# A change to a kernel

A Trainium2 kernel in raw Bass. Each change is traced through the code before it is run; then its result is given, and at the end why.

## The inputs

From the reference program:

~~~python
D_MODEL = 2048
BATCH = 1
SEQ = 256
DEPTH = 2
N_A = DEPTH // 2
N_B = DEPTH - N_A
DIFF_HEADS = 16
DIFF_HEAD_DIM = D_MODEL // DIFF_HEADS // 2
DIFF_V_DIM = 2 * DIFF_HEAD_DIM
SB_HEADS = 16
SB_HEAD_DIM = D_MODEL // SB_HEADS
D_FF = -(-8 * D_MODEL // (3 * 256)) * 256
N_BUCKETS = 32
MAX_DISTANCE = 128
Q_BLOCK = 128
RMS_EPS = 1e-5
kernel_name = "yoco_diff_stickbreaking_trunk"
_drawn_inputs = setup_inputs
def setup_inputs(seed: int = 0) -> dict:
    key = jax.random.key(seed)
    ks = jax.random.split(key, 20)
    D, F = D_MODEL, D_FF
    f32 = jnp.float32
    def w(k, shape, fan_in):
        return jax.random.normal(k, shape, f32) * (fan_in ** -0.5)
    def gain(k, shape):
        return 1.0 + 0.02 * jax.random.normal(k, shape, f32)
    return {
        "x": jax.random.normal(ks[0], (BATCH, SEQ, D), f32),
        "rel_bias": 0.5 * jax.random.normal(ks[1], (N_BUCKETS, DIFF_HEADS), f32),
        "attn_norm_g": gain(ks[2], (DEPTH, D)),
        "ffn_norm_g": gain(ks[3], (DEPTH, D)),
        "diff_w_qkv": w(ks[4], (N_A, D, 3 * D), D),
        "diff_w_o": w(ks[5], (N_A, D, D), D),
        "diff_lambda_q1": 0.1 * jax.random.normal(ks[6], (N_A, DIFF_HEAD_DIM), f32),
        "diff_lambda_k1": 0.1 * jax.random.normal(ks[7], (N_A, DIFF_HEAD_DIM), f32),
        "diff_lambda_q2": 0.1 * jax.random.normal(ks[8], (N_A, DIFF_HEAD_DIM), f32),
        "diff_lambda_k2": 0.1 * jax.random.normal(ks[9], (N_A, DIFF_HEAD_DIM), f32),
        "diff_subln_g": gain(ks[10], (N_A, DIFF_V_DIM)),
        "kv_norm_g": gain(ks[11], (D,)),
        "sb_w_kv": w(ks[12], (D, 2 * D), D),
        "sb_w_q": w(ks[13], (N_B, D, D), D),
        "sb_w_o": w(ks[14], (N_B, D, D), D),
        "ffn_w_gate": w(ks[15], (DEPTH, D, F), D),
        "ffn_w_up": w(ks[16], (DEPTH, D, F), D),
        "ffn_w_down": w(ks[17], (DEPTH, F, D), F),
        "final_norm_g": gain(ks[18], (D,)),
    }
def setup_inputs(seed=0):
    import zlib
    import numpy as np
    out = dict(_drawn_inputs(seed))
    spreads = {}
    factors = {'ffn_norm_g': 3.427,
     'diff_lambda_q1': 2.866,
     'diff_lambda_k2': 8.0,
     'diff_subln_g': 3.328,
     'kv_norm_g': 18.65,
     'final_norm_g': 8.072}
    for name, (base, spread) in spreads.items():
        noise = np.random.default_rng([zlib.crc32(name.encode()), seed]).standard_normal(out[name].shape)
        drawn = base * np.exp(spread * noise) if base else spread * noise
        out[name] = __import__('jax').numpy.asarray(drawn.astype(out[name].dtype))
    for name, factor in factors.items():
        out[name] = (out[name] * factor).astype(out[name].dtype)
    return out
~~~

## The kernel

This version passes the check below. Parts that the changes do not touch are left out, as marked.

~~~python
from collections import namedtuple
from contextlib import ExitStack
import numpy as np
import concourse.bass as bass
from concourse import mybir
F32 = mybir.dt.float32
F32R = mybir.dt.float32r
ALU = mybir.AluOpType
ACT = mybir.ActivationFunctionType
P = 128
D = 2048
S = 256
DEPTH = 2
HEADS = 16
HALF_DIM = 64
D_FF = 5632
EPS = 1e-5
LAMBDA_INIT = 0.2
N_BUCKETS, MAX_DISTANCE = 32, 128
MASKED = -1e30
LN_EXP = "natural_log_exp_and_others"
XT = D // P
CHUNKS = (16, 16, 12)
assert sum(CHUNKS) * P == D_FF
FULL, SHORT = 16, 12
HEAD_UNITS = 3 * HEADS
O_BASE = HEAD_UNITS
# ... lines 28 to 35 left out
FULL_PER_LAYER = UNITS_PER_LAYER - XT
SLOTS = 4
TOK = S // P
Unit = namedtuple("Unit", "n slot lap")
def unit(base, per_group, g, off):
    return Unit(base + per_group * g + off, off % SLOTS,
                base // SLOTS + per_group // SLOTS * g + off // SLOTS)
def wait(eng, sem, value):
    if not (isinstance(value, int) and value <= 0):
        eng.wait_ge(sem, value)
def stand_alone(eng):
    eng.nop(nofuse=True)
def for_groups(eng, n, body, peel_first=False, peel_last=False):
    lo, hi = (1 if peel_first else 0), (n - 1 if peel_last else n)
    if peel_first:
        body(0)
    if hi > lo:
        with eng.Fori(lo, hi) as g:
            body(g)
    if peel_last:
        body(n - 1)
# ... lines 57 to 59 left out
X_HEADS = [0, 0]
# ... lines 61 to 63 left out
for _l in range(DEPTH):
    _x += HEADS
    X_HEADS[_l] = _x
    _x += XT
    X_O[_l] = _x
    for _i, _c in enumerate(CHUNKS):
        _x += _c
        X_ACT[_l][_i] = _x
# ... lines 72 to 77 stand in the diff
    ctx = ExitStack()
    with ctx:
        def sb(name, shape, dt=F32):
            return ctx.enter_context(nc.sbuf_tensor(name, shape, dt))
        def sem(name):
            return ctx.enter_context(nc.semaphore(name))
        raw = sb("raw", [P, SLOTS, FULL * P])
        w_hi = sb("w_hi", [P, 4, FULL * P // 2], F32R)
        w_lo = sb("w_lo", [P, 4, FULL * P // 2], F32R)
        xa = sb("xa", [P, XT, 2 * S], F32R)
        xb = sb("xb", [P, XT, 2 * S], F32R)
        xc = sb("xc", [P, XT, 2 * S], F32R)
        h = sb("h", [P, XT, S])
        tmp = sb("tmp", [P, 2, S])
# ... lines 92 to 97 stand in the diff
        ones = sb("ones", [P, P])
        neg_tri = sb("neg_tri", [P, P])
        neg_ones = sb("neg_ones", [P, P])
        gain = sb("gain", [P, N_GAINS])
        gain_sub = sb("gain_sub", [P, 1])
        eps = sb("eps", [P, 1])
        lam_in = sb("lam_in", [P, 4, HALF_DIM])
        lam_s = sb("lam_s", [P, 8])
        bias = sb("bias", [P, 2, S])
# ... lines 107 to 123 left out
        bank = [ctx.enter_context(nc.psum_tensor(f"bank{i}", [P, 512], F32)) for i in range(SLOTS)]
        ps_s = [ctx.enter_context(nc.psum_tensor(f"ps_s{i}", [P, 512], F32)) for i in range(2)]
        ps_x = ctx.enter_context(nc.psum_tensor("ps_x", [P, 512], F32))
        ps_y = ctx.enter_context(nc.psum_tensor("ps_y", [P, 512], F32))
        all_banks = [bank[0], ps_y, ps_x] + ps_s + bank[1:]
        landed = [sem(f"landed{i}") for i in range(SLOTS)]
        x_landed = [sem(f"x_landed{i}") for i in range(4)]
        consts_landed = sem("consts_landed")
        rows_landed = sem("rows_landed")
# ... lines 133 to 144 stand in the diff
        tmp_ready = sem("tmp_ready")
        summed = sem("summed")
        took = sem("took")
        x_hi = sem("x_hi")
        x_lo = sem("x_lo")
        sq_ready = sem("sq_ready")
        ssq_added = sem("ssq_added")
# ... lines 152 to 157 stand in the diff
        exp_ready = sem("exp_ready")
        dve_chain = sem("dve_chain")
        bias_chain = sem("bias_chain")
# ... lines 161 to 171 left out
        o_normed = sem("o_normed")
        lam_sums = sem("lam_sums")
        lam_exps = sem("lam_exps")
# ... lines 175 to 181 stand in the diff
        stick_exp = sem("stick_exp")
        stick_masked = sem("stick_masked")
        silu_ready = sem("silu_ready")
# ... lines 185 to 191 left out
        def x_tile(buf, t):
            if isinstance(t, int):
                return buf[:, t, 0:S], buf[:, t, S:2 * S]
            return (buf[:, bass.ds(t, 1), 0:S].rearrange("p a s -> p (a s)"),
                    buf[:, bass.ds(t, 1), S:2 * S].rearrange("p a s -> p (a s)"))
        def h_tile(t):
            return h[:, t, :] if isinstance(t, int) else h[:, bass.ds(t, 1), :].rearrange("p a s -> p (a s)")
        def g_col(base, t):
            return gain[:, base + t:base + t + 1] if isinstance(t, int) else gain[:, bass.ds(base + t, 1)]
        def feeds(layer, section):
            if section == "o":
                return [(xa, G_FFN[layer])]
            return [(xa, G_ATTN[1]), (xb, G_KV)] if layer == 0 else []
        block = ctx.enter_context(nc.Block())
        @block.sync
        def _(sp):
            x_fourth = D // 4
            for c in range(4):
# ... lines 210 to 215 left out
                if c == 2:
                    sp.dma_start(raw[:, 0, :], w_full[0]).then_inc(landed[0], 16)
            sp.dma_start(sc[0:N_BUCKETS, 0, 0:HEADS], rel_bias).then_inc(rows_landed, 16)
            sp.dma_start(onehot, bucket_rows).then_inc(rows_landed, 16)
            def load(u, row, src):
                wait(sp, lo_ready, 2 * (u.n - SLOTS) + 2)
                width = FULL * P if src is w_full else SHORT * P
                sp.dma_start(raw[:, u.slot, 0:width], src[row]).then_inc(landed[u.slot], 16)
            def load_bias(head, b):
                wait(sp, max_ready, 2 * (head - 1))
                rows = bass.AP(tensor=bias_rows.tensor, offset=head * 3 * P, ap=[[1, P], [1, S]])
                sp.dma_start(bias[:, b, :], rows).then_inc(bias_landed[b], 16)
            def head_group(g):
                for j in range(4):
                    for r in range(3):
# ... lines 231 to 236 stand in the diff
                        sp.wait_ge(rows_copied, 1)
                        sp.dma_start(bias_rows, rows_sb).then_inc(rows_stored, 16)
                        sp.wait_ge(rows_stored, 16)
                    load_bias(4 * g + j, j % 2)
            for_groups(sp, HEADS // 4, head_group, peel_first=True)
# ... lines 242 to 252 left out
            for b in range(4):
                for t in range(TOK):
                    sp.wait_ge(y_copied, TOK * b + t + 1)
                    sp.dma_start(out[t * P:(t + 1) * P, b * 512:(b + 1) * 512],
                                 raw[:, t, b * 512:(b + 1) * 512]).then_inc(out_stored, 16)
            sp.wait_ge(out_stored, 16 * 4 * TOK)
        @block.tensor
        def _(pe):
            mm = nc.tensor.matmul
            def tile_products(b, u, i, kt, x_buf, n_half, first, last):
                s, o = i // n_half, i % n_half * P
                k = half(u, s)
                mm(bank[b][:, :], w_hi[:, k, o:o + P], x_buf[:, kt, :], start=first, stop=False)
# ... lines 266 to 272 stand in the diff
                    if per_tile:
                        pe.wait_ge(x_lo, x_count - per_tile * (n_tiles - 1 - kt))
                    elif kt == 0:
                        pe.wait_ge(x_lo, x_count - 1)
                    elif kt == n_tiles - 1:
                        pe.wait_ge(x_lo, x_count)
                    last = tile_products(u.slot, u, kt, kt, x_buf, pe_half, kt == 0, kt == n_tiles - 1)
# ... lines 280 to 286 stand in the diff
            def turn_v(i, layer):
                n = HEADS * layer + i
                pe.wait_ge(took, UNITS_PER_LAYER * layer + 3 * i + 3)
                if layer == 0:
                    wait(pe, o_copied, i)
                else:
                    wait(pe, x_lo, X_DOWN0 + i)
                for t in range(TOK):
                    last = nc.tensor.transpose(ps_y[:, t * P:(t + 1) * P], v_t[:, t * P:(t + 1) * P], ident[:, :])
                last.then_inc(v_turned, 1)
# ... lines 297 to 305 left out
            def attention0(r, i):
                new = not isinstance(i, int) or i < HEADS
                prev = not isinstance(i, int) or 1 <= i <= HEADS
                prev2 = not isinstance(i, int) or i >= 2
                if r == 0:
                    if prev:
                        turn_v(i - 1, 0)
                    if prev2:
                        pe.wait_ge(o_squared, i - 1)
                        wait(pe, a_copied, i - 1)
                        mm(ps_x[:, 0:S], ones[:, :], o_sq[:, :], start=True, stop=True).then_inc(o_ss, 1)
# ... lines 317 to 323 stand in the diff
                elif r == 2:
                    if prev:
# ... lines 326 to 331 stand in the diff
                            mm(ps_s[m][:, 0:P], q_t[rows, 0:P], k_t[rows, 0:P], start=True, stop=True)
                            last = mm(ps_s[m][:, P:3 * P], q_t[rows, P:S], k_t[rows, :], start=True, stop=True,
                                      skip_group_check=True)
                            last.then_inc(scores_full, 1)
            def attention1(r, i):
                new = not isinstance(i, int) or i < HEADS
                prev = not isinstance(i, int) or 1 <= i <= HEADS
# ... lines 339 to 356 left out
            for t in range(XT):
                if t % 4 == 0:
                    pe.wait_ge(x_landed[t // 4], 16)
                for k in range(TOK):
                    last = nc.tensor.transpose(all_banks[t // 2][:, (t % 2 * TOK + k) * P:(t % 2 * TOK + k + 1) * P],
# ... lines 362 to 368 left out
            for layer in range(DEPTH):
                base = layer * UNITS_PER_LAYER
                attention = attention0 if layer == 0 else attention1
                def head_group(g):
                    for j in range(4):
                        i = 4 * g + j
                        for r in range(3):
                            kv = layer == 1 and r > 0
                            first = isinstance(g, int) and j == 0 and r == 0
                            products(unit(base, 12, g, 3 * j + r), xb if kv else xa, FULL,
# ... lines 379 to 381 left out
                            attention(r, i)
                for_groups(pe, HEADS // 4, head_group, peel_first=True)
                heads_out = xb if layer == 0 else xc
                for a in range(4):
# ... lines 386 to 394 stand in the diff
                        for n in range(4):
                            if kt == 0:
                                pe.wait_ge(summed, u.n + n - SLOTS + 1)
# ... lines 398 to 405 stand in the diff
                with pe.Fori(1, XT // SLOTS) as g:
                    o_group(g)
                for c, tiles in enumerate(CHUNKS):
                    def gu_group(g):
                        for j in range(SLOTS):
                            first = c == 0 and isinstance(g, int) and j == 0
                            products(unit(base + GU_BASE[c], SLOTS, g, j), xa, FULL, X_O[layer], int(first))
# ... lines 413 to 420 left out
            for t in range(XT):
                b = t // 4 % 4
                pe.wait_ge(y_made, t + 1)
                for k in range(TOK):
                    dst = (bank + ps_s + [ps_x, ps_y])[4 * k + b]
                    if t % 4 == 0 and k == 1 and b == 2:
                        pe.wait_ge(rs_ready, 5)
                    last = nc.tensor.transpose(dst[:, t % 4 * P:(t % 4 + 1) * P], h[:, t, k * P:(k + 1) * P],
# ... lines 429 to 432 left out
        def _(act):
            f = nc.scalar.activation
            def split(u, tiles):
                w = tiles // 2 * P
                for s in range(2):
                    if s == 0:
                        act.wait_ge(landed[u.slot], 16 * u.lap + 16)
                    wait(act, used, 2 * u.n + s - 3)
                    f(w_hi[:, half(u, s), 0:w], raw[:, u.slot, s * w:(s + 1) * w], ACT.Copy).then_inc(hi_ready, 1)
            def read_out(u, full=None):
                act.wait_ge(used, 2 * u.n + 2 if full is None else full)
                wait(act, summed, u.n - 1)
                f(tmp[:, u.slot % 2, :], bank[u.slot][:, S:2 * S], ACT.Copy).then_inc(tmp_ready, 1)
            def feed(n, dst, count):
                for d, (buf, g) in enumerate(dst):
                    stand_alone(act)
                    f(x_tile(buf, n)[0], h_tile(n), ACT.Copy, scale=g_col(g, n)).then_inc(x_hi, 1)
            def square(n, done):
# ... lines 451 to 468 stand in the diff
                prev2 = not isinstance(i, int) or i >= 2
                if r == 0:
                    if prev:
                        act.wait_ge(v_turned, i)
                        wait(act, o_full, i - 1)
                        f(v_tok[:, :], ps_y[:, 0:S], ACT.Copy).then_inc(v_copied, 1)
                    if prev2:
                        act.wait_ge(o_ss, i - 1)
                        wait(act, o_normed, i - 2)
                        f(o_sq[:, :], ps_x[:, 0:S], ACT.Ln, bias=eps[:, 0:1], scale=1.0 / P).then_inc(o_ln, 1)
                        act.wait_ge(o_ln, i - 1)
                        f(o_rs[:, :], o_sq[:, :], ACT.Exp, scale=-0.5).then_inc(o_rs_ready, 1)
# ... lines 481 to 484 left out
                elif r == 2:
# ... lines 486 to 489 left out
                    if new:
                        for m in range(2):
                            act.wait_ge(max_ready, 2 * i + m + 1)
                            for q, cols in enumerate((slice(0, P), slice(P, 3 * P))):
                                c = 2 * m + q
                                last = f(sc[:, m, cols], sc[:, m, cols], ACT.Exp, bias=small[:, c:c + 1],
                                         accum_out=small[:, 4 + c:5 + c])
                            last.then_inc(exp_ready, 1)
            def attention1(r, i):
# ... lines 499 to 506 left out
                elif r == 2:
                    if prev:
                        act.wait_ge(o_full, HEADS + i)
                        stand_alone(act)
                        f(x_tile(xc, i - 1)[0], ps_y[:, 0:S], ACT.Copy).then_inc(x_hi, 1)
                    if new:
                        act.wait_ge(scores_full, 2 * HEADS + i + 1)
                        wait(act, cum_full, i)
                        f(sc[:, 1, :], ps_s[0][:, 0:3 * P], ACT.Abs).then_inc(sp_parts, 1)
                        act.wait_ge(sp_parts, 3 * i + 1)
                        f(sc[:, 1, :], sc[:, 1, :], ACT.Exp, scale=-1.0).then_inc(sp_parts, 1)
                        act.wait_ge(sp_parts, 3 * i + 2)
                        f(sc[:, 1, :], sc[:, 1, :], ACT.Ln, bias=1.0).then_inc(sp_parts, 1)
            nc.scalar.preload_act_table_set(LN_EXP)
            act.wait_ge(consts_landed, 32)
# ... lines 522 to 533 stand in the diff
                base = layer * UNITS_PER_LAYER
                attention = attention0 if layer == 0 else attention1
                if layer > 0:
                    nc.scalar.preload_act_table_set(LN_EXP)
                def head_group(g):
                    for j in range(4):
                        for r in range(3):
# ... lines 541 to 569 stand in the diff
                                      2 * layer + 1)
                for c, tiles in enumerate(CHUNKS):
                    last_chunk = c == len(CHUNKS) - 1
                    n_groups = 2 * tiles // SLOTS
                    pairs = base // UNITS_PER_LAYER * sum(CHUNKS) + sum(CHUNKS[:c])
                    def gu_group(g):
                        for j in range(SLOTS):
# ... lines 577 to 583 stand in the diff
                            pair = 2 * g + j // 2
                            if j % 2 == 0:
                                f(gate_silu[:, :], gate[:, :], ACT.Silu).then_inc(silu_ready, 1)
                            else:
                                stand_alone(act)
                                f(x_tile(xc, pair)[0], hidden[:, :], ACT.Copy).then_inc(x_hi, 1)
                    for_groups(act, n_groups, gu_group, peel_first=c == 0, peel_last=last_chunk)
                    norm = 2 * layer + 2 if last_chunk else None
                    n_down = XT // SLOTS
                    def down_group(g):
                        for j in range(SLOTS):
                            if not last_chunk:
                                nxt = FULL
                            elif last_two(g, n_down, j):
                                nxt = 0 if layer == DEPTH - 1 else FULL
                            else:
                                nxt = SHORT
                            residual_unit(unit(base + DOWN_BASE[c], SLOTS, g, j), SLOTS * g + j, nxt,
# ... lines 602 to 608 stand in the diff
                for k in range(TOK):
                    f(raw[:, k, b * 512:(b + 1) * 512], spare[4 * k + b][:, :], ACT.Copy).then_inc(y_copied, 1)
        @block.vector
        def _(dve):
            v = nc.vector
            def split(u, tiles):
                w = tiles // 2 * P
                for s in range(2):
                    dve.wait_ge(hi_ready, 2 * u.n + s + 1)
                    k = half(u, s)
                    v.tensor_tensor(w_lo[:, k, 0:w], raw[:, u.slot, s * w:(s + 1) * w],
                                    w_hi[:, k, 0:w].bitcast(F32), ALU.subtract).then_inc(lo_ready, 1)
            def read_out(u):
                dve.wait_ge(tmp_ready, u.n + 1)
# ... lines 623 to 628 stand in the diff
                    dve.wait_ge(x_hi, count + d + 1)
                    v.scalar_tensor_tensor(lo, h_tile(n), g_col(g, n), hi.bitcast(F32),
                                           ALU.mult, ALU.subtract).then_inc(x_lo, 1)
            def attention0(r, i, b=0, lap=0):
                new = not isinstance(i, int) or i < HEADS
                prev = not isinstance(i, int) or 1 <= i <= HEADS
                prev2 = not isinstance(i, int) or i >= 2
                if r == 0 and prev:
# ... lines 637 to 642 left out
                    for q, cols in enumerate((slice(0, P), slice(P, 3 * P))):
                        last = v.tensor_scalar(sc[:, 1, cols], sc[:, 1, cols], small[:, 12 + q:13 + q], None, ALU.mult)
                    last.then_inc(dve_chain, 1)
                    dve.wait_ge(dve_chain, 3 * (i - 1) + 3)
                    for q, cols in enumerate((slice(0, P), slice(P, 3 * P))):
                        last = v.scalar_tensor_tensor(sc[:, 0, cols], sc[:, 0, cols], small[:, 8 + q:9 + q],
                                                      sc[:, 1, cols], ALU.mult, ALU.add)
                    last.then_inc(a_ready, 1)
                elif r == 1:
# ... lines 652 to 655 left out
                    if prev2:
                        hi, lo = x_tile(xb, i - 2)
# ... lines 658 to 667 left out
            def biased_scores(i, b, lap):
# ... lines 669 to 672 left out
                for m in range(2):
# ... lines 674 to 677 left out
                    last = v.tensor_tensor_reduce(sc[:, m, P:3 * P], ps_s[m][:, P:3 * P], rev[:, :], 1.0, MASKED,
# ... lines 679 to 683 left out
            def attention1(r, i, b=0, lap=0):
                new = not isinstance(i, int) or i < HEADS
                prev = not isinstance(i, int) or 1 <= i <= HEADS
                if r == 2:
                    if prev:
                        hi, lo = x_tile(xc, i - 1)
                        dve.wait_ge(x_hi, X_DOWN0 + i)
                        v.tensor_tensor(lo, ps_y[:, 0:S], hi.bitcast(F32), ALU.subtract).then_inc(x_lo, 1)
                    if new:
                        dve.wait_ge(sp_parts, 3 * i + 3)
                        v.scalar_tensor_tensor(sc[:, 0, :], ps_s[0][:, 0:3 * P], 0.0, sc[:, 1, :],
                                               ALU.max, ALU.add).then_inc(sp_ready, 1)
            v.memset(sc[N_BUCKETS:N_BUCKETS + 1, 0, 0:HEADS], MASKED).then_inc(rel_made, 1)
            dve.wait_ge(consts_landed, 32)
# ... lines 698 to 713 stand in the diff
            v.tensor_tensor(lam_s[:, 4:5], lam_s[:, 3:4], lam_s[:, 2:3], ALU.subtract).then_inc(lam_made, 1)
            dve.wait_ge(lam_made, 1)
            v.tensor_scalar(lam_s[:, 5:6], lam_s[:, 4:5], -LAMBDA_INIT, None, ALU.add).then_inc(lam_made, 1)
            dve.wait_ge(lam_made, 2)
            dve.wait_ge(sub_made, 1)
            for layer in range(DEPTH):
                base = layer * UNITS_PER_LAYER
                attention = attention0 if layer == 0 else attention1
                def head_group(g):
# ... lines 723 to 747 stand in the diff
                                      X_HEADS[layer] + SLOTS * g + j)
                for c, tiles in enumerate(CHUNKS):
                    last_chunk = c == len(CHUNKS) - 1
                    n_groups = 2 * tiles // SLOTS
                    pairs = layer * sum(CHUNKS) + sum(CHUNKS[:c])
                    x_before = X_ACT[layer][c] - tiles
# ... lines 754 to 759 stand in the diff
                            if j % 2 == 1:
# ... lines 761 to 767 stand in the diff
                        for j in range(SLOTS):
                            if not last_chunk:
                                nxt = FULL
                            elif last_two(g, n_down, j):
                                nxt = 0 if layer == DEPTH - 1 else FULL
                            else:
                                nxt = SHORT
                            n = SLOTS * g + j
# ... lines 776 to 781 stand in the diff
                                       ALU.mult, ALU.mult).then_inc(y_made, 1)
        @block.gpsimd
        def _(pool):
            p = nc.gpsimd
# ... lines 786 to 799 stand in the diff
                p.tensor_tensor(ssq[:, :], ssq[:, :], sq[:, :], ALU.add).then_inc(ssq_added, 1)
# ... lines 801 to 809 stand in the diff
                    pool.wait_ge(o_rs_ready, i - 1)
                    p.tensor_tensor(o_rs[:, :], o_raw[:, :], o_rs[:, :], ALU.mult).then_inc(o_normed, 1)
            def diagonals(buf):
# ... lines 813 to 825 left out
            for layer in range(DEPTH):
                base = layer * UNITS_PER_LAYER
                attention = attention0 if layer == 0 else attention1
                def head_group(g):
                    for j in range(4):
                        i = 4 * g + j
                        for r in range(3):
# ... lines 833 to 841 left out
                            p.tensor_tensor((q_t, k_t, v_t)[r][:, :], total[:, u.slot % 2, :],
                                            (rs_q if r == 0 else rs)[:, :], ALU.mult).then_inc(took, 1)
                            attention(r, i)
                for_groups(pool, HEADS // 4, head_group, peel_first=True)
                for r in range(3):
                    attention(r, HEADS)
                if layer == 0:
                    attention(0, HEADS + 1)
                def residual_unit(u, n, count):
                    pool.wait_ge(summed, u.n + 1)
                    p.tensor_tensor(h_tile(n), h_tile(n), total[:, u.slot % 2, :], ALU.add).then_inc(took, 1)
                    if count is not None:
                        add_square(count)
# ... lines 855 to 861 stand in the diff
                    def gu_group(g):
                        for j in range(SLOTS):
                            u = unit(base + GU_BASE[c], SLOTS, g, j)
                            if c == 0 and isinstance(g, int) and j == 0:
                                clear_squares(2 * layer + 1)
                                pool.wait_ge(rs_ready, 2 * layer + 2)
                            pair = 2 * g + j // 2
                            pool.wait_ge(summed, u.n + 1)
                            if j % 2 == 0:
                                p.tensor_tensor(gate[:, :], total[:, u.slot % 2, :], rs[:, :], ALU.mult)\
                                 .then_inc(took, 1)
# ... lines 873 to 875 left out
                            else:
                                pool.wait_ge(w_ready, pairs + pair + 1)
                                pool.wait_ge(x_lo, X_ACT[layer][c] - tiles + pair)
                                p.tensor_tensor(hidden[:, :], total[:, u.slot % 2, :], gate_w[:, :], ALU.mult)\
                                 .then_inc(took, 1)
                    for_groups(pool, 2 * tiles // SLOTS, gu_group, peel_first=c == 0)
                    def down_group(g):
# ... lines 883 to 889 stand in the diff
    exact = N_BUCKETS // 2
    n = np.arange(3 * P - (P - 1))
# ... lines 892 to 898 left out
def weight_units(inputs):
# ... lines 900 to 902 left out
    full = np.empty((DEPTH * FULL_PER_LAYER, P, FULL * P), np.float32)
    short = np.empty((DEPTH * XT, P, SHORT * P), np.float32)
    for layer in range(DEPTH):
# ... lines 906 to 934 left out
def kernel(**inputs):
# ... lines 936 to 938 left out
    full, short = weight_units(inputs)
# ... lines 940 to 960 left out
~~~

## The check

Each version is built for the chip and then run in the instruction-level simulator with its race detector on. The run must end, and the outputs must be finite and agree with the reference within bounds. A version can fail by a data race, a semaphore race, a deadlock, NaN or inf, wrong values, a read of memory that it has not written, or a refusal by the build. The simulator fills memory that was never written with NaN and refuses most reads of bytes that still belong to an earlier tile.

## Change 1, to the kernel above

~~~diff
--- before.py
+++ after.py
@@ -72,6 +72,7 @@
     if _l == 0:
         _x += 2 * XT
 X_DOWN0 = X_ACT[0][2] + 2 * XT
+NORM_STEPS = 3
 G_ATTN, G_FFN, G_KV, G_FINAL, G_SUBLN = (0, 16), (32, 48), 64, 80, 96
 N_GAINS = 97
 def trunk(nc, w_full, w_short, x, gains, lambdas, rel_bias, bucket_rows, bias_rows, out):
@@ -92,6 +93,9 @@
         total = sb("total", [P, 2, S])
         rs = sb("rs", [P, S])
         rs_q = sb("rs_q", [P, S])
+        mean_sq = sb("mean_sq", [P, S])
+        token_sq = sb("token_sq", [P, TOK, 4])
+        token_ss = sb("token_ss", [P, TOK])
         ssq = sb("ssq", [P, S])
         sq = sb("sq", [P, S])
         ident = sb("ident", [P, P])
@@ -133,12 +137,16 @@
         rows_stored = sem("rows_stored")
         bias_landed = [sem(f"bias_landed{i}") for i in range(2)]
         out_stored = sem("out_stored")
+        eps_made = sem("eps_made")
         consts_made = sem("consts_made")
         rel_made = sem("rel_made")
         rows_full = sem("rows_full")
         rows_copied = sem("rows_copied")
         turned_in = sem("turned_in")
         h_made = sem("h_made")
+        token_squared = sem("token_squared")
+        token_summed = sem("token_summed")
+        ssq_placed = sem("ssq_placed")
         hi_ready = sem("hi_ready")
         lo_ready = sem("lo_ready")
         used = sem("used")
@@ -152,6 +160,9 @@
         ssq_zeroed = sem("ssq_zeroed")
         norm_full = sem("norm_full")
         norm_ln = sem("norm_ln")
+        rs_rough = sem("rs_rough")
+        norm_chain = sem("norm_chain")
+        rs_refined = sem("rs_refined")
         rs_ready = sem("rs_ready")
         scores_full = sem("scores_full")
         max_ready = sem("max_ready")
@@ -175,7 +186,6 @@
         lam_made = sem("lam_made")
         sub_made = sem("sub_made")
         sp_parts = sem("sp_parts")
-        act_chain = sem("act_chain")
         sp_ready = sem("sp_ready")
         sp_masked = sem("sp_masked")
         cum_full = sem("cum_full")
@@ -231,6 +241,7 @@
                         u = unit(0, 12, g, 3 * j + r)
                         if isinstance(g, int) and u.n in (2, 3):
                             wait(sp, turned_in, XT // 2)
+                            wait(sp, token_squared, 4 * TOK)
                         if not (isinstance(g, int) and u.n == 0):
                             load(u, u.n, w_full)
                     if isinstance(g, int) and j == 0:
@@ -266,7 +277,10 @@
                 return mm(bank[b][:, 0:S], w_lo[:, k, o:o + P], x_buf[:, kt, 0:S], start=False, stop=last)
             def products(u, x_buf, n_tiles, x_count, per_tile=0):
                 pe_half = n_tiles // 2
-                wait(pe, summed, u.n - SLOTS + 1)
+                if isinstance(u.n, int) and u.n < SLOTS:
+                    pe.wait_ge(h_made, all_banks.index(bank[u.slot]) + 1)
+                else:
+                    wait(pe, summed, u.n - SLOTS + 1)
                 for kt in range(n_tiles):
                     if kt % pe_half == 0:
                         wait(pe, lo_ready, 2 * u.n + kt // pe_half + 1)
@@ -280,7 +294,11 @@
                     if kt % pe_half == pe_half - 1:
                         last.then_inc(used, 1)
             def norm_sum(n):
-                pe.wait_ge(ssq_added, XT * (n + 1))
+                if n == 0:
+                    pe.wait_ge(ssq_placed, TOK)
+                    pe.wait_ge(h_made, 3)
+                else:
+                    pe.wait_ge(ssq_added, XT * n)
                 wait(pe, o_ln, HEADS if n >= 1 else 0)
                 wait(pe, rs_ready, n)
                 mm(ps_x[:, 0:S], ones[:, :], ssq[:, :], start=True, stop=True).then_inc(norm_full, 1)
@@ -317,7 +335,7 @@
                 elif r == 1 and prev:
                     pe.wait_ge(a_ready, i)
                     wait(pe, o_ln, i - 1)
-                    wait(pe, norm_ln, 1)
+                    wait(pe, rs_ready, 1)
                     for b in range(3):
                         last = nc.tensor.transpose(ps_x[:, b * P:(b + 1) * P], sc[:, 0, b * P:(b + 1) * P], ident[:, :])
                     last.then_inc(a_turned, 1)
@@ -326,6 +344,8 @@
                         weigh_v(i - 1, 0)
                     if new:
                         pe.wait_ge(took, 3 * i + 2)
+                        if isinstance(i, int) and i == 0:
+                            pe.wait_ge(h_made, 5)
                         wait(pe, max_ready, 2 * i)
                         for m in range(2):
                             rows = slice(m * HALF_DIM, (m + 1) * HALF_DIM)
@@ -386,9 +406,6 @@
                     u = unit(base + O_BASE, SLOTS, 0, a)
                     for kk in range(4):
                         kt = 4 * a + kk
-                        if kt == XT - 1:
-                            if layer == 0:
-                                attention(0, HEADS + 1)
                         wait(pe, x_lo, X_HEADS[layer] - XT + kt + 1)
                         if kk % 2 == 0:
                             pe.wait_ge(lo_ready, 2 * u.n + kk // 2 + 1)
@@ -398,8 +415,10 @@
                             last = tile_products(n, u, 4 * kk + n, kt, heads_out, 8, kt == 0, kt == XT - 1)
                         if kk % 2 == 1:
                             last.then_inc(used, 1)
-                    if a < 3:
-                        attention(a, HEADS)
+                        if kt in (3, 5, 9):
+                            attention((3, 5, 9).index(kt), HEADS)
+                        elif kt == 12 and layer == 0:
+                            attention(0, HEADS + 1)
                 def o_group(g):
                     for j in range(SLOTS):
                         products(unit(base + O_BASE, SLOTS, g, j), heads_out, FULL, X_HEADS[layer])
@@ -451,18 +470,11 @@
                 wait(act, ssq_added, done)
                 stand_alone(act)
                 f(sq[:, :], h_tile(n), ACT.Square).then_inc(sq_ready, 1)
-            def norm_scale(n, q_scale):
+            def norm_scale(n):
                 act.wait_ge(norm_full, n + 1)
-                f(ssq_ln, ps_x[:, 0:S], ACT.Ln, bias=eps[:, 0:1], scale=1.0 / D).then_inc(norm_ln, 1)
+                f(rs[:, :], ps_x[:, 0:S], ACT.Ln, bias=eps[:, 0:1], scale=1.0 / D).then_inc(norm_ln, 1)
                 act.wait_ge(norm_ln, n + 1)
-                f(rs[:, :], ssq_ln, ACT.Exp, scale=-0.5).then_inc(act_chain, 1)
-                act.wait_ge(act_chain, chain_next())
-                f(rs_q[:, :], rs[:, :], ACT.Copy, scale=q_scale).then_inc(rs_ready, 1)
-            ssq_ln = rs_q[:, :]
-            chain = [0]
-            def chain_next():
-                chain[0] += 1
-                return chain[0]
+                f(rs[:, :], rs[:, :], ACT.Exp, scale=-0.5).then_inc(rs_rough, 1)
             def attention0(r, i):
                 new = not isinstance(i, int) or i < HEADS
                 prev = not isinstance(i, int) or 1 <= i <= HEADS
@@ -522,12 +534,17 @@
             act.wait_ge(lam_sums, 2)
             f(lam_s[:, 2:4], lam_s[:, 0:2], ACT.Exp).then_inc(lam_exps, 1)
             f(gain_sub[:, 0:1], gain[:, G_SUBLN:G_SUBLN + 1], ACT.Copy, scale=1.0 - LAMBDA_INIT).then_inc(sub_made, 1)
-            act.wait_ge(ssq_zeroed, 1)
+            act.wait_ge(eps_made, 1)
             for t in range(XT):
-                act.wait_ge(h_made, t // 2 + 1)
-                feed(t, [(xa, G_ATTN[0])], t)
-                square(t, t)
-                if t == 7:
+                if t % 4 == 0:
+                    act.wait_ge(x_landed[t // 4], 16)
+                    for k in range(TOK):
+                        f(xb[:, t // 2 + k, :], raw[:, 2 + k, t * P:(t + 4) * P], ACT.Square,
+                          accum_out=token_sq[:, k, t // 4:t // 4 + 1]).then_inc(token_squared, 1)
+                act.wait_ge(turned_in, t // 2 + 1)
+                f(x_tile(xa, t)[0], all_banks[t // 2][:, t % 2 * S:(t % 2 + 1) * S], ACT.Copy,
+                  scale=g_col(G_ATTN[0], t)).then_inc(x_hi, 1)
+                if t == 11:
                     split(unit(0, SLOTS, 0, 0), FULL)
             split(unit(0, SLOTS, 0, 1), FULL)
             for layer in range(DEPTH):
@@ -541,29 +558,36 @@
                             off = 3 * j + r
                             read_out(unit(base, 12, g, off))
                             if isinstance(g, int) and off == 0:
-                                norm_scale(2 * layer, (HALF_DIM if layer == 0 else P) ** -0.5)
+                                norm_scale(2 * layer)
                             split(unit(base, 12, g, off + 2), FULL)
                             attention(r, 4 * g + j)
                 for_groups(act, HEADS // 4, head_group, peel_first=True)
-                def residual_unit(u, n, next_tiles, dst, norm, full=None, other=None):
-                    read_out(u, full)
-                    if other is not None and n == 0:
-                        split(other, FULL)
+                def finish(u, n, dst, norm):
+                    act.wait_ge(took, u.n + 1)
+                    feed(n, dst, 0)
+                    square(n, XT * (norm - 1) + n)
+                def residual_unit(u, n, next_tiles, dst, norm):
+                    read_out(u)
                     if next_tiles:
                         split(Unit(u.n + 2, (u.slot + 2) % SLOTS, u.lap + (u.slot + 2) // SLOTS), next_tiles)
                     if norm is not None:
-                        act.wait_ge(took, u.n + 1)
-                        feed(n, dst, 0)
-                        square(n, XT * norm + n)
-                for a in range(3):
-                    split(unit(base + O_BASE, SLOTS, 0, a + 2), FULL)
-                    attention(a, HEADS)
+                        finish(u, n, dst, norm)
+                split(unit(base + O_BASE, SLOTS, 0, 2), FULL)
+                attention(0, HEADS)
+                attention(1, HEADS)
+                split(unit(base + O_BASE, SLOTS, 0, 3), FULL)
+                attention(2, HEADS)
+                split(unit(base + O_BASE, SLOTS, 1, 0), FULL)
                 if layer == 0:
                     attention(0, HEADS + 1)
                     attention(1, HEADS + 1)
-                for n in range(4):
-                    residual_unit(unit(base + O_BASE, SLOTS, 0, n), n, 0, feeds(layer, "o"), 2 * layer + 1,
-                                  2 * (base + O_BASE) + 2 * SLOTS, unit(base + O_BASE, SLOTS, 1, 1))
+                for n in range(SLOTS + 1):
+                    if n < SLOTS:
+                        read_out(unit(base + O_BASE, SLOTS, 0, n), 2 * (base + O_BASE) + 2 * SLOTS)
+                    if n == 0:
+                        split(unit(base + O_BASE, SLOTS, 1, 1), FULL)
+                    else:
+                        finish(unit(base + O_BASE, SLOTS, 0, n - 1), n - 1, feeds(layer, "o"), 2 * layer + 1)
                 with act.Fori(1, XT // SLOTS) as g:
                     for j in range(SLOTS):
                         residual_unit(unit(base + O_BASE, SLOTS, g, j), SLOTS * g + j, FULL, feeds(layer, "o"),
@@ -577,7 +601,7 @@
                             u = unit(base + GU_BASE[c], SLOTS, g, j)
                             read_out(u)
                             if c == 0 and isinstance(g, int) and g == 0 and j == 0:
-                                norm_scale(2 * layer + 1, 1.0)
+                                norm_scale(2 * layer + 1)
                             split(unit(base + GU_BASE[c], SLOTS, g, j + 2),
                                   SHORT if last_chunk and last_two(g, n_groups, j) else FULL)
                             act.wait_ge(took, u.n + 1)
@@ -602,7 +626,7 @@
                                           feeds(layer, "down"), norm)
                     for_groups(act, n_down, down_group, peel_last=last_chunk)
             nc.scalar.preload_act_table_set(LN_EXP)
-            norm_scale(4, 1.0)
+            norm_scale(4)
             spare = (bank + ps_s + [ps_x, ps_y])
             for b in range(4):
                 act.wait_ge(y_turned, b + 1)
@@ -623,6 +647,23 @@
                 wait(dve, took, u.n - 1)
                 v.tensor_tensor(total[:, u.slot % 2, :], bank[u.slot][:, 0:S], tmp[:, u.slot % 2, :],
                                 ALU.add).then_inc(summed, 1)
+            def norm_scale(n, q_scale=None):
+                steps = NORM_STEPS * n
+                dve.wait_ge(norm_full, n + 1)
+                v.tensor_scalar(mean_sq[:, :], ps_x[:, 0:S], 1.0 / D, EPS, ALU.mult, ALU.add).then_inc(norm_chain, 1)
+                dve.wait_ge(rs_rough, n + 1)
+                wait(dve, norm_chain, steps + 1)
+                v.scalar_tensor_tensor(mean_sq[:, :], mean_sq[:, :], -0.5, rs[:, :], ALU.mult, ALU.mult)\
+                 .then_inc(norm_chain, 1)
+                dve.wait_ge(norm_chain, steps + 2)
+                v.tensor_tensor(mean_sq[:, :], mean_sq[:, :], rs[:, :], ALU.mult).then_inc(norm_chain, 1)
+                dve.wait_ge(norm_chain, steps + 3)
+                last = v.scalar_tensor_tensor(rs[:, :], mean_sq[:, :], 1.5, rs[:, :], ALU.add, ALU.mult)
+                if q_scale is not None:
+                    last.then_inc(rs_refined, 1)
+                    dve.wait_ge(rs_refined, n // 2 + 1)
+                    last = v.tensor_scalar(rs_q[:, :], rs[:, :], q_scale, None, ALU.mult)
+                last.then_inc(rs_ready, 1)
             def feed(n, dst, count):
                 for d, (buf, g) in enumerate(dst):
                     hi, lo = x_tile(buf, n)
@@ -698,16 +739,25 @@
             for m in range(2):
                 v.tensor_tensor_reduce(lam_in[:, 2 * m, :], lam_in[:, 2 * m, :], lam_in[:, 2 * m + 1, :], 1.0, 0.0,
                                        ALU.mult, ALU.add, lam_s[:, m:m + 1]).then_inc(lam_sums, 1)
-            for t in range(XT // 2):
+            def keep_pair(t):
                 dve.wait_ge(turned_in, t + 1)
                 v.tensor_copy(h[:, 2 * t:2 * t + 2, :].rearrange("p a s -> p (a s)"), all_banks[t][:, :])\
                  .then_inc(h_made, 1)
-                for n in (2 * t, 2 * t + 1):
-                    dve.wait_ge(h_made, t + 1)
-                    feed(n, [(xa, G_ATTN[0])], n)
+            for t in range(XT):
+                dve.wait_ge(x_hi, t + 1)
+                hi, lo = x_tile(xa, t)
+                v.scalar_tensor_tensor(lo, all_banks[t // 2][:, t % 2 * S:(t % 2 + 1) * S], g_col(G_ATTN[0], t),
+                                       hi.bitcast(F32), ALU.mult, ALU.subtract).then_inc(x_lo, 1)
+                if t % 4 == 1 and t < 12:
+                    keep_pair(t // 4)
+                if t == 11:
+                    split(unit(0, SLOTS, 0, 0), FULL)
+            dve.wait_ge(token_squared, 4 * TOK)
+            v.tensor_reduce(token_ss[:, :], token_sq[:, :, :], mybir.AxisListType.X, ALU.add).then_inc(token_summed, 1)
+            for t in range(3, XT // 2):
+                keep_pair(t)
                 if t == 3:
-                    split(unit(0, SLOTS, 0, 0), FULL)
-            split(unit(0, SLOTS, 0, 1), FULL)
+                    split(unit(0, SLOTS, 0, 1), FULL)
             dve.wait_ge(rows_full, 1)
             v.tensor_copy(rows_sb, ps_y[0:HEADS, 0:3 * P]).then_inc(rows_copied, 1)
             dve.wait_ge(lam_exps, 1)
@@ -723,25 +773,32 @@
                     for j in range(4):
                         for r in range(3):
                             read_out(unit(base, 12, g, 3 * j + r))
+                            if isinstance(g, int) and j == 0 and r == 0:
+                                norm_scale(2 * layer, (HALF_DIM if layer == 0 else P) ** -0.5)
                             split(unit(base, 12, g, 3 * j + r + 2), FULL)
                             attention(r, 4 * g + j, j % 2, 2 * g + j // 2)
                 for_groups(dve, HEADS // 4, head_group, peel_first=True)
-                def residual_unit(u, n, next_tiles, dst, count, other=None):
+                def residual_unit(u, n, next_tiles, dst, count):
                     read_out(u)
-                    if other is not None and n == 0:
-                        split(other, FULL)
                     if next_tiles:
                         split(Unit(u.n + 2, (u.slot + 2) % SLOTS, 0), next_tiles)
                     feed(n, dst, count)
-                for a in range(3):
-                    split(unit(base + O_BASE, SLOTS, 0, a + 2), FULL)
-                    attention(a, HEADS)
+                split(unit(base + O_BASE, SLOTS, 0, 2), FULL)
+                attention(0, HEADS)
+                attention(1, HEADS)
+                split(unit(base + O_BASE, SLOTS, 0, 3), FULL)
+                attention(2, HEADS)
+                split(unit(base + O_BASE, SLOTS, 1, 0), FULL)
                 if layer == 0:
                     attention(0, HEADS + 1)
                     attention(1, HEADS + 1)
-                for n in range(4):
-                    residual_unit(unit(base + O_BASE, SLOTS, 0, n), n, 0, feeds(layer, "o"), X_HEADS[layer] + n,
-                                  unit(base + O_BASE, SLOTS, 1, 1))
+                for n in range(SLOTS + 1):
+                    if n < SLOTS:
+                        read_out(unit(base + O_BASE, SLOTS, 0, n))
+                    if n == 0:
+                        split(unit(base + O_BASE, SLOTS, 1, 1), FULL)
+                    else:
+                        feed(n - 1, feeds(layer, "o"), X_HEADS[layer] + n - 1)
                 with dve.Fori(1, XT // SLOTS) as g:
                     for j in range(SLOTS):
                         residual_unit(unit(base + O_BASE, SLOTS, g, j), SLOTS * g + j, FULL, feeds(layer, "o"),
@@ -754,6 +811,8 @@
                     def gu_group(g):
                         for j in range(SLOTS):
                             read_out(unit(base + GU_BASE[c], SLOTS, g, j))
+                            if c == 0 and isinstance(g, int) and g == 0 and j == 0:
+                                norm_scale(2 * layer + 1)
                             split(unit(base + GU_BASE[c], SLOTS, g, j + 2),
                                   SHORT if last_chunk and last_two(g, n_groups, j) else FULL)
                             pair = 2 * g + j // 2
@@ -761,7 +820,7 @@
                                 hi, lo = x_tile(xc, pair)
                                 dve.wait_ge(x_hi, x_before + pair + 1)
                                 v.tensor_tensor(lo, hidden[:, :], hi.bitcast(F32), ALU.subtract).then_inc(x_lo, 1)
-                    for_groups(dve, n_groups, gu_group, peel_last=last_chunk)
+                    for_groups(dve, n_groups, gu_group, peel_first=c == 0, peel_last=last_chunk)
                     n_down = XT // SLOTS
                     dst = feeds(layer, "down") if last_chunk else []
                     def down_group(g):
@@ -776,6 +835,7 @@
                             residual_unit(unit(base + DOWN_BASE[c], SLOTS, g, j), n, nxt, dst,
                                           X_ACT[layer][c] + 2 * n)
                     for_groups(dve, n_down, down_group, peel_last=last_chunk)
+            norm_scale(4)
             dve.wait_ge(rs_ready, 5)
             for t in range(XT):
                 v.scalar_tensor_tensor(h[:, t, :], h[:, t, :], gain[:, G_FINAL + t:G_FINAL + t + 1], rs[:, :],
@@ -786,14 +846,12 @@
             p.memset(ident[:, :], 0.0).then_inc(pool_chain, 1)
             p.memset(ones[:, :], 1.0)
             p.memset(neg_ones[:, :], -1.0).then_inc(pool_chain, 1)
-            p.memset(eps[:, :], EPS)
+            p.memset(eps[:, :], EPS).then_inc(eps_made, 1)
             pool.wait_ge(pool_chain, 2)
             p.affine_select(out=ident[:, :], in_=ident[:, :], compare_op=ALU.not_equal, fill=1.0, base=0,
                             pattern=[[-1, P]], channel_multiplier=1)
             p.affine_select(out=neg_tri[:, :], in_=neg_ones[:, :], compare_op=ALU.is_ge, fill=0.0, base=0,
                             pattern=[[-1, P]], channel_multiplier=1).then_inc(consts_made, 1)
-            p.memset(ssq[:, :], 0.0).then_inc(ssq_zeroed, 1)
-            pool.wait_ge(ssq_zeroed, 1)
             def add_square(count):
                 pool.wait_ge(sq_ready, count)
                 wait(pool, ssq_added, count - 1)
@@ -801,9 +859,12 @@
             def clear_squares(norm):
                 pool.wait_ge(norm_full, norm + 1)
                 p.memset(ssq[:, :], 0.0).then_inc(ssq_zeroed, 1)
-                pool.wait_ge(ssq_zeroed, norm + 2)
-            for t in range(XT):
-                add_square(t + 1)
+                pool.wait_ge(ssq_zeroed, norm + 1)
+            pool.wait_ge(consts_made, 1)
+            pool.wait_ge(token_summed, 1)
+            for k in range(TOK):
+                p.tensor_scalar(ssq[:, k * P:(k + 1) * P], ident[:, :], token_ss[:, k:k + 1], None, ALU.mult)\
+                 .then_inc(ssq_placed, 1)
             def attention0(r, i):
                 prev2 = not isinstance(i, int) or i >= 2
                 if r == 0 and prev2:
@@ -855,7 +916,7 @@
                 def o_group(g):
                     for j in range(SLOTS):
                         n = SLOTS * g + j
-                        residual_unit(unit(base + O_BASE, SLOTS, g, j), n, XT * (2 * layer + 1) + n + 1)
+                        residual_unit(unit(base + O_BASE, SLOTS, g, j), n, XT * 2 * layer + n + 1)
                 for_groups(pool, XT // SLOTS, o_group)
                 for c, tiles in enumerate(CHUNKS):
                     pairs = layer * sum(CHUNKS) + sum(CHUNKS[:c])
@@ -883,7 +944,7 @@
                         for j in range(SLOTS):
                             n = SLOTS * g + j
                             residual_unit(unit(base + DOWN_BASE[c], SLOTS, g, j), n,
-                                          XT * (2 * layer + 2) + n + 1 if c == len(CHUNKS) - 1 else None)
+                                          XT * (2 * layer + 1) + n + 1 if c == len(CHUNKS) - 1 else None)
                     for_groups(pool, XT // SLOTS, down_group)
 def bucket_rows_by_shape():
     rows = np.zeros((N_BUCKETS + 1, 3 * P), np.float32)
~~~

### Trace

1. Hunks in order.
 - `NORM_STEPS = 3`.
 - New SBUF: `mean_sq` (1 KiB), `token_sq` (32 B), `token_ss` (8 B).
 - New semaphores `eps_made`, `token_squared`, `token_summed`, `ssq_placed`, `rs_rough`, `norm_chain`, `rs_refined`; `act_chain` goes.
 - SP: units 2 and 3 also wait `token_squared`.
 - PE: `products` waits `h_made` for units 0 to 3; `norm_sum` counts; `ps_x` wait moves to `rs_ready`; `h_made` 5 before the first scores; last-head attention moved inside the first O group.
 - ACT: two-step `norm_scale`, token-major squares into `xb`, feed straight from PSUM, reordered O phase.
 - DVE: Newton `norm_scale`, start loop, O phase, gate/up peel.
 - Pool: `ssq` starts as diagonals; `ssq_zeroed` and `ssq_added` counts shift.

2. Input squares. ACT at t=0,4,8,12 waits `x_landed[t // 4]` and reads `raw[:, 2 + k, t*P:(t+4)*P]`, 512 columns. The output rows of `xb` are `t // 2 + k`: 0,1,2,3,4,5,6,7. `token_sq[:, k, 0..3]` is filled fully, and `token_squared` ends at 8 = `4 * TOK`. Can a weight load overwrite raw slots 2 and 3 too early? `wait(sp, token_squared, 4 * TOK)` stands beside `turned_in` 8. The lines that load x are left out; PE's same wait on 16 covers the fourth. Later `xb` writes follow on ACT behind its wait on `o_normed`, or on DVE behind a later `x_hi`.

3. Sum into `ssq`. DVE waits 8, reduces [P,2,4] to [P,2], increments `token_summed`. Pool waits that and `consts_made`, then writes `ident * token_ss[:, k]` into columns k*128 to k*128+127. Ones times that diagonal gives each column its token's sum on every partition, which is the layout `rs` needs. Both `ssq` halves are written before `ssq_placed` reaches 2. All Pool operands are SBUF, each core using its own partitions.

4. Does removing ACT's `ssq_zeroed` wait expose `eps`? `act.wait_ge(eps_made, 1)` replaces it, and the increment sits on the `eps` memset itself. `ones` precedes `consts_made` on Pool, and `norm_sum(0)` waits `ssq_placed`, issued after that.

5. Counts without the first 16 adds.
 - Layer 0 O: `XT*2*0+n+1` = 1..16; down 17..32; layer 1 O 33..48; down 49..64.
 - ACT's `square` waits `XT*(norm-1)+n`: norm 1 gives 0..15, norm 2 gives 16..31.
 - `norm_sum(1)` waits 16, `norm_sum(4)` 64.
 - `clear_squares(norm)` for 0,1,2,3 yields `ssq_zeroed` 1..4, matching `norm + 1`. The call for even norms lies in left-out lines.

6. PSUM at the start. `all_banks` is bank0, ps_y, ps_x, ps_s0, ps_s1, bank1, bank2, bank3. ACT reads pair t after `turned_in`; DVE reads it after `x_hi`. `keep_pair(0)` runs after tile 1, `keep_pair(1)` after tile 5, `keep_pair(2)` after tile 9, the rest after tile 15. Does `h_made` k+1 prove ACT is finished with bank k? By then DVE has waited `x_hi` at least 2k+2, so yes. PE waits 1, 6, 7, 8 for banks 0 to 3, 3 for `ps_x`, 5 for both score banks. The wait for the bias rows in `ps_y` is in left-out lines; if it rested on `x_lo` 16, tile 15 follows `keep_pair(1)` on DVE.

7. A question remains on reads. ACT tile 1 and DVE tile 0 may read bank0 together, and in `norm_scale` both engines wait only `norm_full` before reading `ps_x[:, 0:S]`. The Trainium skill's PSUM page says that two engines reading one bank and quadrant at once raise `PSUM_COLLISION` on the chip. No bytes are written by either, so as memory values nothing is racing; whether the simulator's detector counts read against read is not shown. This stays open as a possible B.

8. Newton. `mean_sq` = sum/D + EPS; then times -0.5 times r; times r; (1.5 + that) times r. That is the right step. `norm_chain` rises by three: for n=0 waits 1,2,3; for n=4 waits 13,14,15. `rs_refined` is 1 at n=0 and 2 at n=2, equal to `n // 2 + 1`. `rs_ready` rises once per norm to 5. Each dependent DVE step has its own wait, as the skill's VectorE page requires for read-after-write.

9. ACT now writes Ln directly into `rs`. Are old readers done? For n=1 `norm_full` 2 follows `ssq_added` 16, which Pool issues after its head multiplications by `rs`; n=2 follows the gate products likewise. DVE's own reads end before `rs_ready`, and `norm_sum` has `wait(pe, rs_ready, n)`. PE overwriting `ps_x` needs both readers finished: `rs_ready` 1 covers ACT through `rs_rough`. In layer 1 PE reaches scores through `took`, hence after Pool saw the scale.

10. DVE calls in the group bodies are in peeled code: heads at g=0, and gate/up with `peel_first=c == 0`, so the g==0 body is traced once. Only chunk 2 peels last, so no norm is emitted twice.

11. O phase, deadlock question, with O the first unit. ACT's split of O+2 needs `used` 2O+1 and 2O+2: kt 1 and 3. PE then runs attention(0), and after kt 5 attention(1). ACT's split of O+3 needs 2O+3 and 2O+4: kt 5 and 7. Attention(2) follows kt 9, whose weights O+2 are split already. Split O+4 needs 2O+5 and 2O+6: kt 9 and 11, which need no more attention. At kt 12, layer 0 runs attention(0,17); kt 14 needs head 14 from attention(1,16), kt 15 head 15 from attention(1,17), both after it. In layer 1 head 15 comes from attention(2,16). DVE keeps the same order as ACT, so no cycle appears.

12. Residuals n=0..4. ACT reads out n, then finishes n-1 after `took` O+n. Pool increments `took` before `add_square`, so it does not hold ACT. DVE's `read_out(2)` waits `took` O+1; `tmp` and `total` alternate two slots under `summed` and `took`. Trip 4 only finishes unit 3. `x_hi` and `x_lo` totals are unchanged.

13. Space grows by about 1 KiB; the total cannot be formed from the printed lines. `onehot` and `rows_sb` appear as views whose definitions are left out; whether either overlays `xb` is not visible.

14. Weighing: no certain fault was found. The riskiest new access is the pair of `ps_x` reads in `norm_scale`, closed against writers by `wait(pe, rs_ready, n)` but unordered between the readers. The forecast is a pass, with a bank conflict report as the main alternative.

Verdict before the run: it passes the check (chance of passing: 75 in 100).

### Result

The version failed with a data race.

~~~text
PsumBankConflict: PSUM bank conflict (core 0): DVE READ(bank0) and the earlier Activation READ(bank0) both use PSUM bank 0, partitions 0-31, and nothing orders them: the earlier instruction is Activation instruction #6 and engine DVE is only synchronized with Activation instructions through #5.
Prior Instruction I-6433 : ACT Activation wait:S[turned_in]>=1 out=[dt.float32r@xa_set+512:[[8192, 128], [1, 256]]] in=[dt.float32@bank0_set+256:[[512, 128], [1, 256]], 0, dt.float32@gain_set+1:[[97, 128], [1, 1]], 0] func=ActivationFunctionType.Copy  update:S[x_hi]++1
Current Instruction I-10025 : DVE TensorScalarPtr wait:S[x_hi]>=1 out=[dt.float32r@xa_set+256:[[8192, 128], [1, 256]]] in=[dt.float32@bank0_set:[[512, 128], [1, 256]], dt.float32@gain_set:[[97, 128], [1, 1]], dt.float32@xa_set:[[8192, 128], [1, 256]]] op0=AluOpType.mult reverse0=False op1=AluOpType.subtract reverse1=False apply_transpose=False is_tensor_scalar_addr=False is_scalar_tensor_tensor=True is_tensor_tensor_scan=False negate_second_output=False  update:S[x_lo]++1
~~~

## Trying a fix

Step 7 found it: Activation instruction I-6433 reads bank0 at +256 as tile 1; DVE I-10025 reads tile 0 after `x_hi>=1`, which covers Activation only through #5. DVE must wait for both tiles of a bank and, in `norm_scale`, for `norm_ln`.

~~~diff
--- before.py
+++ after.py
@@ -650,5 +650,5 @@
             def norm_scale(n, q_scale=None):
                 steps = NORM_STEPS * n
-                dve.wait_ge(norm_full, n + 1)
+                dve.wait_ge(norm_ln, n + 1)
                 v.tensor_scalar(mean_sq[:, :], ps_x[:, 0:S], 1.0 / D, EPS, ALU.mult, ALU.add).then_inc(norm_chain, 1)
                 dve.wait_ge(rs_rough, n + 1)
@@ -745,5 +745,5 @@
                  .then_inc(h_made, 1)
             for t in range(XT):
-                dve.wait_ge(x_hi, t + 1)
+                dve.wait_ge(x_hi, t // 2 * 2 + 2)
                 hi, lo = x_tile(xa, t)
                 v.scalar_tensor_tensor(lo, all_banks[t // 2][:, t % 2 * S:(t % 2 + 1) * S], g_col(G_ATTN[0], t),
~~~

DVE now reads each start bank after both ACT copies, and `ps_x` after ACT's `Ln`, which itself follows `norm_full`. ACT waits for no DVE result in either stretch, so the later waits should close no cycle, and they add no increments or space. The remaining risk is a hidden second fault: `xb` may be overlaid by `onehot` or `rows_sb`, and the bias-row wait on `ps_y` is left out. A pass is more likely than not. Chance of passing: 77 in 100.

The patched version passed the check.

The run confirms that the check passes with both waits in place; it does not test the `norm_ln` hunk alone, and the patched version was not run on a chip. The patch cures the fault. It gives up the overlap of DVE's subtraction of an even tile with ACT's copy of the odd tile in the same bank, and of DVE's first step in `norm_scale` with ACT's `Ln`; both are overlaps that the rule forbids. Odd tiles wait for the same count as before.

## Why change 1 failed

The rule comes from the message and the Trainium skill's PSUM page: two engines may not be in one bank and quadrant together, reads included. The page reports ScalarE-read with VectorE-read raising `PSUM_COLLISION` on 20 of 20 executes with overlapped streams, mostly with wrong data. Before the change, DVE alone copied each bank to `h`, and ACT read `h` after `h_made`.

The trace in hindsight. Step 7 named both pairs and quoted the rule, then left them open on whether "the simulator's detector counts read against read is not shown". The page it cites says that colliding reads mostly return wrong data, so "nothing is racing" was no comfort. The count `t + 1` against two tiles per bank already showed the two reads unordered at every even t, bank0 being the case t = 0.

Step 14 said "no certain fault was found" and forecast a pass, although it rightly called the `ps_x` pair "unordered between the readers". It also ranked `ps_x` above the bank0 pair, which comes earlier. The patched version orders both.

Step 6 holds for `keep_pair`, which needs ACT finished with the bank, but did not apply that test to DVE's subtraction at even t.

To carry over. When a change lets ScalarE and VectorE both read one PSUM bank in the same quadrant, list the reads that each engine makes of it and check that every pair across the two engines is ordered one way or the other. Here the second engine's wait has to cover both reads of the first. Reads of different columns, or two reads released by one semaphore with nothing else between them, can still collide.
